# A change to a kernel

A Trainium2 kernel in raw Bass. Each change is traced through the code before it is run; then its result is given, and at the end why.

## The inputs

From the reference program:

~~~python
D_MODEL = 1024
BATCH = 1
SEQ = 1024
DEPTH = 1
DEC_BATCH = 8
DEC_SEQ = 4
PAST_LEN = 4096
PAGE_SIZE = 128
MIX_WIDTH = D_MODEL
NSA_WIDTH = MIX_WIDTH // 2
POOL_WIDTH = MIX_WIDTH - NSA_WIDTH
HEAD_DIM = 64
N_HEADS = NSA_WIDTH // HEAD_DIM
N_KV_HEADS = 2
GROUP = N_HEADS // N_KV_HEADS
ROPE_DIM = HEAD_DIM // 4
ROPE_THETA = 500000.0
CMP_BLOCK = 32
CMP_STRIDE = 16
CMP_HIDDEN = 256
SLC_BLOCK = 64
TOPK_BLOCKS = 16
WINDOW = 512
Q_BLOCK = 128
POOL_WINDOWS = (2, 4, 8, 16)
POOL_GROUP_WIDTH = POOL_WIDTH // len(POOL_WINDOWS)
POOL_STATE = max(POOL_WINDOWS) - 1
D_FF = 2816
RMS_EPS = 1e-6
FORCE_SCORE = 1e4
NEG_INF = -1e30
ATTN_SCALE = HEAD_DIM ** -0.5
KV_WIDTH = 2 * N_KV_HEADS * HEAD_DIM
OFF_KV_CMP = NSA_WIDTH
OFF_KV_SLC = OFF_KV_CMP + KV_WIDTH
OFF_KV_WIN = OFF_KV_SLC + KV_WIDTH
OFF_GATE = OFF_KV_WIN + KV_WIDTH
OFF_POOL = OFF_GATE + 3 * N_HEADS
IN_WIDTH = OFF_POOL + POOL_WIDTH
kernel_name = 'nsa_pool_macaron_hybrid_step'
~~~

The reference program's inputs, by name, type and shape:

~~~text
x_prompt: float32 [1, 1024, 1024]
x_sample: float32 [8, 4, 1024]
cache_kv_cmp: float32 [1, 320, 128, 2, 2, 64]
cache_kv_slc: float32 [1, 320, 128, 2, 2, 64]
page_table: int32 [8, 32]
state_kv_win: float32 [1, 8, 512, 2, 2, 64]
state_pool: float32 [1, 8, 15, 512]
n_ffn1: float32 [1, 1024]
w_ffn1_gate: float32 [1, 1024, 2816]
w_ffn1_up: float32 [1, 1024, 2816]
w_ffn1_down: float32 [1, 2816, 1024]
n_mix: float32 [1, 1024]
w_in: float32 [1, 1024, 1816]
w_cmp_k1: float32 [1, 2048, 256]
w_cmp_k2: float32 [1, 256, 64]
pe_cmp_k: float32 [1, 32, 64]
w_cmp_v1: float32 [1, 2048, 256]
w_cmp_v2: float32 [1, 256, 64]
pe_cmp_v: float32 [1, 32, 64]
w_pool: float32 [1, 4, 128, 128]
pool_scale: float32 [1, 512]
w_out: float32 [1, 1024, 1024]
n_ffn2: float32 [1, 1024]
w_ffn2_gate: float32 [1, 1024, 2816]
w_ffn2_up: float32 [1, 1024, 2816]
w_ffn2_down: float32 [1, 2816, 1024]
n_final: float32 [1024]
~~~

## The kernel

This version passes the check below. Parts that the changes do not touch are left out, as marked.

~~~python
from contextlib import ExitStack
import numpy as np
import concourse.bass as bass
from concourse import mybir
F32 = mybir.dt.float32
F32R = mybir.dt.float32r
I32 = mybir.dt.int32
ACT = mybir.ActivationFunctionType
ALU = mybir.AluOpType
AX = mybir.AxisListType
P = 128
BANK = 512
D_MODEL, SEQ, DEC_BATCH, DEC_SEQ = 1024, 1024, 8, 4
LOWS_AHEAD = 3
PAST_LEN, PAGE, WINDOW = 4096, 128, 512
N_SAMPLE = DEC_BATCH * DEC_SEQ
T = SEQ + N_SAMPLE
CHUNKS = 3
CH = T // CHUNKS
KT = D_MODEL // P
TT = SEQ // P + 1
D_FF = 2816
FT = D_FF // P
HD, N_HEADS, N_KV, GROUP = 64, 8, 2, 4
NSA_WIDTH, POOL_WIDTH, KV_WIDTH = 512, 512, 256
OFF_CMP, OFF_SLC, OFF_WIN, OFF_GATE = 512, 768, 1024, 1280
OFF_POOL = OFF_GATE + 3 * N_HEADS
IN_WIDTH = OFF_POOL + POOL_WIDTH
CMP_STRIDE, CMP_HIDDEN, CMP_BLOCK = 16, 256, 32
SLC_BLOCK = 64
POOL_WINDOWS = (2, 4, 8, 16)
POOL_STATE = 15
# ... lines 33 to 37 left out
        self.sem, self.n = sem, 0
# ... lines 39 to 44 left out
class Mem:
    def __init__(self, nc):
        self.nc, self.serial, self.stage_sems, self.ended_sems = nc, 0, [], []
    def sem(self, name):
        self.stage_sems.append(self.lasting_sem(name))
        return self.stage_sems[-1]
    def lasting_sem(self, name):
        self.serial += 1
        return self.nc.alloc_semaphore(name=f"{name}_{self.serial}")
# ... lines 54 to 62 left out
    def sb(self, stack, name, shape, dt=F32, side=None):
        self.serial += 1
        return stack.enter_context(self.nc.sbuf_tensor(f"{name}_{self.serial}", shape, dt, side=side))
    def ps(self, stack, name, shape=(P, BANK)):
        self.serial += 1
        return stack.enter_context(self.nc.psum_tensor(f"{name}_{self.serial}", list(shape), F32))
def product3(pe, out, w_hi, w_lo, x_hi, x_lo, first, last, onto=False):
# ... lines 70 to 74 left out
class LateNorm:
    def __init__(self, mem, scope, late_scope, K, name, side=None, lasting=False, folded=(), bare=False):
        self.K, self.folded = K, folded
        self.gain = mem.sb(scope, name + "_gain", [P, KT], side=side)
# ... lines 79 to 81 left out
        sem = mem.lasting_sem if lasting else mem.sem
        self.gain_in = sem(name + "_gain_in")
# ... lines 84 to 93 left out
    def load(self, sp, gain):
        sp.dma_start(self.gain[:], gain).then_inc(self.gain_in, 16)
    def square(self, act, xT, c):
        for k in range(0, KT, KT // 2):
            if c:
# ... lines 99 to 107 stand in the diff
        act.wait_ge(self.var_done, c + 1)
        act.activation(self.inv[:, chunk(c)], self.var_of(c), ACT.Sqrt).then_inc(self.root_done, 1)
    def folds(self, c):
# ... lines 111 to 133 left out
    def low(self, dve, xT, h_hi, h_lo, c, ks=range(KT)):
        dve.wait_ge(self.gain_in, 16)
        for k in ks:
            dve.wait_ge(self.hi_done, KT * c + k + 1)
            dve.scalar_tensor_tensor(h_lo[:, k, chunk(c)], xT[:, k, chunk(c)], self.gain[:, k:k + 1],
                                     h_hi[:, k, chunk(c)].bitcast(F32), ALU.mult, ALU.subtract).then_inc(self.lo_done, 1)
# ... lines 140 to 155 left out
class FinishRows:
    def __init__(self, mem, scope, K, xT, gain_row, y_prompt, y_sample):
        self.K, self.xT, self.gain_row, self.targets = K, xT, gain_row, (y_prompt, y_sample)
        self.gain = mem.sb(scope, "fin_gain", [P, D_MODEL])
# ... lines 160 to 162 left out
        self.gain_in, self.turned = mem.sem("fin_gain_in"), mem.sem("fin_turned")
# ... lines 164 to 177 left out
    def load(self, sp):
        sp.dma_start(self.gain[:], self.gain_row.to_broadcast([P, D_MODEL])).then_inc(self.gain_in, 16)
    def store(self, sp, t):
# ... lines 181 to 184 left out
        target = self.targets[0][t * P:t * P + n, :] if t < TT - 1 else self.targets[1]
        sp.dma_start(target, self.y[t][0:n, :]).then_inc(self.out_sem[t], 16)
    def wait_stored(self, sp):
        for sem in self.out_sem:
# ... lines 189 to 223 left out
    def invert_and_left(self, dve, t):
# ... lines 225 to 236 left out
        width = BANK if self.shared(t) else D_MODEL
        dve.scalar_tensor_tensor(y[0:n, 0:width], self.banks[t][0:n, 0:width], inv, self.gain[0:n, 0:width],
                                 ALU.mult, ALU.mult).then_inc(self.left_done, 1)
class TokenNorm:
    def __init__(self, mem, scope, early_scope, name, K, sums, inv):
        self.K, self.sums, self.inv = K, sums, inv
# ... lines 243 to 281 left out
    def take(self, act, i):
        first, last = 4 * P * i, min(4 * P * (i + 1), T)
        act.wait_ge(self.spread_done, min(4 * (i + 1), TT))
        act.activation(self.inv[:, first:last], self.banks[i][:, 0:last - first], ACT.Copy).then_inc(self.taken, 1)
def stage_ffn(nc, mem, K, xT, gain, w_gate, w_up, w_down, name, b_sum, copies=(), copied=None,
              ahead=None, finish=None, prepared=None):
    PAIRS = FT // 2
    KH = KT // 2
# ... lines 290 to 292 left out
    PLAIN_FORMS = (0, 4, 6, 7)
    PLACE_OF = {0: (0, 0), 4: (KH, 0), 5: (KH, 1), 6: (0, 1), 1: (0, 2), 3: (KH, 2)}
    HIGH_ORDER, LOW_ORDER = (1, 2, 3, 6), (2, 1, 3, 6)
    SUM_OF = {1: (0, 1), 2: (1, 2), 3: (0, 3), 5: (1, 4)}
# ... lines 297 to 301 left out
    wd_v = w_down.rearrange("(f p) n -> p f n", p=P)
    def order_of(q):
# ... lines 304 to 311 stand in the diff
        inv = norm.inv
        if finish:
            with ExitStack() as fin_scope:
                gain_row, y_prompt, y_sample, others_stored = finish
                fin = FinishRows(mem, fin_scope, K, xT, gain_row, y_prompt, y_sample)
        w_hi = mem.sb(scope, name + "_w_hi", [P, 4, KH, P], F32R)
# ... lines 318 to 325 left out
        with ExitStack() as landing:
            last_sum = mem.sb(landing, name + "_last_sum", [P, KH, CH])
        last_lo = mem.sb(scope, name + "_last_lo", [P, KH, CH], F32R)
        last_hi = mem.sb(scope, name + "_last_hi", [P, KH, CH], F32R)
        with ExitStack() as after:
            next_sq = mem.sb(after, name + "_next_sq", [P, KT, CH])
# ... lines 332 to 340 stand in the diff
            wd_raw = flat_w[:, 0:2 * D_MODEL].rearrange("p (s n) -> p s n", s=2)
            spare_temp = flat_w[:, 2 * D_MODEL:2 * D_MODEL + CH]
            wd_lo = wd_lo[:, 0:2 * D_MODEL].rearrange("p (s n) -> p s n", s=2)
        else:
            with ExitStack() as landing:
                wd_raw = mem.sb(landing, name + "_wd_raw", [P, 2, D_MODEL])[:]
            wd_lo = mem.sb(scope, name + "_wd_lo", [P, 2, D_MODEL], F32R)[:]
# ... lines 348 to 350 left out
        norm.tmp = above
        doubles = [mem.ps(scope, f"{name}_bank{i}", (P, 2 * BANK)) for i in range(4)]
        singles = [x[:, i * BANK:(i + 1) * BANK] for x in doubles for i in range(2)]
        bank_1, bank_6, bank_5, bank_7, bank_gate, bank_up = [x[:, 0:CH] for x in singles[2:8]]
        down_bank = [x[:, 0:CH] for x in singles[0:4]]
# ... lines 356 to 363 stand in the diff
                                                mem.sem(name + "_b_hi_done"), mem.sem(name + "_b_lo_done"))
        s_hi_done, s_lo_done = mem.sem(name + "_s_hi_done"), mem.sem(name + "_s_lo_done")
# ... lines 366 to 412 left out
        with nc.Block() as block:
            @block.gpsimd
            def _(pool):
                if copies:
                    pool.wait_ge(raw_landed[1][1], 32)
                for target, source in copies:
                    pool.dma_start(target, source).then_inc(copied, 16)
                if finish:
                    pool.wait_ge(fin.gain_in, 16)
# ... lines 422 to 425 left out
            def _(sp):
                def load_half(v, j, k, split):
                    if v:
                        sp.wait_ge(w_lo_done, 8 * v - 16 + split if v > 2 else 4 * v - 3 + 2 * j + k // KH)
                    sp.dma_start(gu_raw[:, j, k:k + KH], (wg_v, wu_v)[j][:, k:k + KH, v, :]).then_inc(
                        raw_landed[j][k // KH], 16)
                def load_raw(v):
                    load_half(v, 0, 0, 4)
                    load_half(v, 0, KH, 6)
                    load_half(v, 1, 0, 7)
                    load_half(v, 1, KH, 8)
                def load_down(q):
# ... lines 438 to 446 stand in the diff
                    if q + 1 < PAIRS:
                        load_raw(2 * q + 2)
                if finish:
                    sp.wait_ge(product_done, event(FT, 0))
                    fin.load(sp)
# ... lines 452 to 456 left out
                if ahead:
# ... lines 458 to 460 left out
                    sp.dma_start(next_load[0], next_load[1]).then_inc(next_landed, 16)
                    sp.wait_ge(next_norm.gain_in, 16)
            @block.scalar
            def _(act):
                def high_w(v, i):
# ... lines 466 to 468 left out
                    else:
                        act.wait_ge(raw_landed[RAW_OF[i][0]][RAW_OF[i][1] // KH], 16 * v + 16)
                    if n >= 4:
                        act.wait_ge(product_done, form_used(n - 4))
                    act.activation(w_hi[:, n % 4], form(i), ACT.Copy).then_inc(w_hi_done, 1)
                def scale(i, c, k0):
                    whole = operand(i)[0]
                    act.wait_ge(norm.gain_in, 16)
# ... lines 477 to 480 left out
                def high_b(i, count):
                    act.wait_ge(b_made, count)
                    whole, high, _ = operand(i)
                    act.activation(high, whole, ACT.Copy).then_inc(b_hi_done, 1)
                def high_s(k0):
                    for k in range(k0, k0 + KH):
                        act.activation(s_hi[:, k], xT[:, k, chunk(2)], ACT.Copy,
                                       scale=norm.gain[:, k:k + 1]).then_inc(s_hi_done, 1)
# ... lines 489 to 491 left out
                def high_a(g, c):
                    act.wait_ge(act_done[c], g + 1)
# ... lines 494 to 503 stand in the diff
                    token_norm.diagonals(act)
                high_s(0)
                high_s(KH)
                if prepared:
                    norm.square(act, xT, 2)
# ... lines 509 to 603 left out
            def _(dve):
                def sum_w(v, i):
                    gate_1, gate_2, up_1, up_2 = gu_raw[:, 0, 0:KH], gu_raw[:, 0, KH:KT], gu_raw[:, 1, 0:KH], gu_raw[:, 1, KH:KT]
                    at, count = SUM_OF[i]
# ... lines 608 to 629 left out
                def low_b(i):
                    whole, high, low = operand(i)
                    dve.wait_ge(b_hi_done, HIGH_ORDER.index(i) + 1)
                    dve.wait_ge(b_made, READ_BY[i])
                    dve.tensor_tensor(low, whole, high.bitcast(F32), ALU.subtract).then_inc(b_lo_done, 1)
# ... lines 635 to 642 left out
                def activate(g, c, up, ready, count):
                    dve.wait_ge(silu_scaled[c], g + 1)
                    dve.wait_ge(ready, count)
                    dve.tensor_tensor(gate_of[c], gate_of[c], up, ALU.mult).then_inc(act_done[c], 1)
# ... lines 647 to 661 left out
                def down_low(q):
                    dve.wait_ge(wd_hi_done, q + 1)
                    dve.tensor_tensor(wd_lo, wd_raw, wd_hi[:].bitcast(F32), ALU.subtract).then_inc(wd_split, 1)
                def first_tile():
# ... lines 666 to 674 stand in the diff
                    low_s(0)
                    low_s(KH)
                    if prepared:
# ... lines 678 to 691 left out
                    if prepared:
                        norm.invert(dve, 2)
                    activate(0, 1, bank_7, product_done, event(0, 4))
                    plain_gate(0, 2, bank_gate, 5)
# ... lines 696 to 701 stand in the diff
                    low_w(1, 7)
                    low_a(0, 2)
                def second_tile():
                    if not prepared:
# ... lines 706 to 838 left out
            def _(pe):
# ... lines 840 to 844 left out
                def strassen(g, i, which, out, opens):
                    if g == 2 and which in LOW_ORDER:
                        pe.wait_ge(b_lo_done, LOW_ORDER.index(which) + 1)
                    _, high, low = operand(which)
# ... lines 849 to 861 left out
                def first_tile():
                    for c in range(CHUNKS):
                        for j, bank in enumerate(((bank_1, bank_5, bank_gate)[c], (bank_6, bank_7, bank_up)[c])):
                            for k in range(KT):
# ... lines 866 to 872 left out
                                high, low = ((s_hi[:, k, :], s_lo[:, k, :]) if c == 2 else
# ... lines 874 to 883 left out
                def second_tile():
                    for slot in range(4):
                        j, half = slot // 2, slot % 2
                        pe.wait_ge(w_lo_done, 4 + slot + 1)
                        for c in (1, 0, 2):
# ... lines 889 to 891 left out
                            for part in range(KH):
                                k = KH * half + part
                                high, low = ((s_hi[:, k, :], s_lo[:, k, :]) if c == 2 else
# ... lines 895 to 989 left out
def stage_compress_prompt(nc, mem, K, packed, w1_first, w1_second, w2, bias, kc_out, vc_out, constants, narrow,
# ... lines 991 to 995 left out
    UNITS = KT // 2
    with ExitStack() as scope:
# ... lines 998 to 1005 left out
        rows = [mem.sb(scope, f"cp_rows{j}", [P, CMP_HIDDEN]) for j in range(2)]
# ... lines 1007 to 1014 left out
        turned, x_hi_done, x_ready = mem.sem("cp_turned"), mem.sem("cp_x_hi_done"), mem.sem("cp_x_ready")
# ... lines 1016 to 1020 left out
        with nc.Block() as block:
# ... lines 1022 to 1085 left out
            def _(pe):
# ... lines 1087 to 1133 left out
                for q in range(UNITS):
                    turn(0, q)
                pe.wait_ge(zeroed, 1)
                hidden_of(0, after_first)
                hidden_of(1, after_second)
# ... lines 1139 to 1145 stand in the diff
    SLOTS = CMP_BLOCK // CMP_STRIDE
# ... lines 1147 to 1152 stand in the diff
    TOTAL = NS * UNITS
    LAST = (NS - 1) * UNITS
    GELU_AFTER, SECOND_AFTER = AHEAD + 1, AHEAD + 2
# ... lines 1156 to 1158 left out
    turn_list, place = [], {}
# ... lines 1160 to 1174 left out
        place[x] = i
        taken_by_dve.append((taken_by_dve[-1] if i else 0) + (x[0] != "x" or x[2] == 0))
    with ExitStack() as scope:
        raw = trunk[:].rearrange("p k t -> p (k t)")[:, 0:2 * ROW].rearrange("p (h n) -> p h n", h=2)
        with ExitStack() as x_scope:
            x_in = [mem.sb(x_scope, f"cs_x_in{i}", [P, D_MODEL]) for i in range(XRING)]
        page_int = mem.sb(scope, "cs_page_int", [N_PAGES, NS], I32)
        page_float = mem.sb(scope, "cs_page_float", [N_PAGES, NS])
# ... lines 1183 to 1189 stand in the diff
        w1_lo = [mem.sb(scope, f"cs_w1_lo{j}", [P, 3, KT, CMP_HIDDEN], F32R) for j in range(2)]
        w2_sb = mem.sb(scope, "cs_w2", [P, 2, NF, HD])
        pe_sb = mem.sb(scope, "cs_pe", [P, 2, SLOTS * KT])
        x = [mem.sb(scope, f"cs_x{i}", [P, 3, WIDTH + 2]) for i in range(RING)]
        x_hi = [mem.sb(scope, f"cs_x_hi{i}", [P, 3, WIDTH + 2], F32R) for i in range(RING)]
        x_lo = [mem.sb(scope, f"cs_x_lo{i}", [P, 3, WIDTH + 2], F32R) for i in range(RING)]
# ... lines 1196 to 1203 stand in the diff
        index_landed, pages_ready = mem.sem("cs_index_landed"), mem.sem("cs_pages_ready")
        rows_done, rows_ready = mem.sem("cs_rows_done"), mem.sem("cs_rows_ready")
        w_landed = [mem.sem(f"cs_w_landed{j}") for j in range(2)]
        pe_landed, w2_landed = mem.sem("cs_pe_landed"), mem.sem("cs_w2_landed")
        raw_landed = [[mem.sem(f"cs_raw_landed{i}{h}") for h in range(2)] for i in range(2)]
        x_landed = [mem.sem(f"cs_x_landed{i}") for i in range(XRING)]
# ... lines 1210 to 1212 left out
        packed_done, turned, turn_taken = mem.sem("cs_packed_done"), mem.sem("cs_turned"), mem.sem("cs_turn_taken")
        x_half_taken, x_squared = mem.sem("cs_x_half_taken"), mem.sem("cs_x_squared")
        odd_done, x_hi_done = mem.sem("cs_odd_done"), mem.sem("cs_x_hi_done")
        diff_lo_done, odd_lo_done = mem.sem("cs_diff_lo_done"), mem.sem("cs_odd_lo_done")
# ... lines 1217 to 1223 stand in the diff
            return tile[:, m, 0:WIDTH].rearrange("p (g n) -> p g n", g=N_KV)
        mem.begin_stage()
        with nc.Block() as block:
            @block.sync
            def _(sp):
                def load_x(t):
                    if t < XRING:
                        sp.wait_ge(turned, place[("c", LAST + KT - 1)] + 1)
                    else:
                        sp.wait_ge(turned, place[("x", t - XRING, 1)] + 1)
                        sp.wait_ge(x_squared, t - XRING + 1)
                    if t < TT - 1:
                        sp.dma_start(x_in[t % XRING][:], x_prompt[t * P:(t + 1) * P, :]).then_inc(x_landed[t % XRING], 16)
                    else:
# ... lines 1238 to 1245 stand in the diff
                for j in range(2):
                    if j == 1:
                        for target, rows in constants:
                            sp.dma_start(target, rows).then_inc(constants_landed, 16)
                        for i in range(2):
                            sp.dma_start(pe_sb[:, i], pe_cols[i]).then_inc(pe_landed, 16)
                        for h in range(2):
                            sp.wait_ge(raw_landed[0][h], 16)
# ... lines 1254 to 1257 left out
                for b in range(NS - 2):
                    save(b)
# ... lines 1260 to 1268 stand in the diff
                    pool.tensor_tensor(whole[j][:, ODD, k0:k1], whole[j][:, 0, k0:k1], whole[j][:, 1, k0:k1],
                                       ALU.add).then_inc(w_summed, 1)
# ... lines 1271 to 1275 left out
                def gather(b, h):
                    if b:
                        pool.wait_ge(packed_done, 4 * b - 1 + h)
                    pool.indirect_dma_start(raw[:, h], None, source,
                                            bass.IndirectOffsetOnAxis(ap=rows_of[:, h, b:b + 1], axis=0)
                                            ).then_inc(raw_landed[b % 2][h], 16)
# ... lines 1282 to 1296 left out
            def _(act):
                def high_w1(j, k0, k1):
                    for m in range(3):
                        last = act.activation(w1_hi[j][:, m, k0:k1], whole[j][:, m, k0:k1], ACT.Copy)
                    last.then_inc(w_hi_done, 1)
                def pack(b, j, h):
                    act.wait_ge(raw_landed[b % 2][h], 16 * (b // 2 + 1))
# ... lines 1304 to 1310 stand in the diff
                    else:
                        act.wait_ge(mm_done, n // KT * (KT - 1) + n % KT + 1)
                def take_odd(n):
                    i, s = place[("c", n)], n % RING
                    act.wait_ge(turned, i + 1)
                    if n >= RING:
                        act.wait_ge(odd_lo_done, n - RING + 1)
                    act.activation(chunks_of(x[s], ODD), both(turn_bank[i % 2])[:, 1], ACT.Copy).then_inc(odd_done, 1)
                def high_x(n):
                    i, s = place[("c", n)], n % RING
                    act.wait_ge(turn_taken, taken_by_dve[i])
                    if n >= RING:
                        read(n - RING)
                    act.activation(x_hi[s][:], x[s][:], ACT.Copy).then_inc(x_hi_done, 1)
                def take_shared(b, j):
                    for f in range(NF):
# ... lines 1327 to 1329 left out
                        act.activation(shared[:, f], sum_bank[f][ODD][:, 0:WIDTH].rearrange("p (g n) -> p g n", g=N_KV),
                                       ACT.Copy).then_inc(shared_done, 1)
                def take_x_half(t):
                    i = place[("x", t, 1)]
                    rows = P if t < TT - 1 else N_SAMPLE
                    act.wait_ge(turned, i + 1)
                    act.activation(trunk[:, 4:8, t * P:t * P + rows],
                                   turn_bank[i % 2][:].rearrange("p (k n) -> p k n", k=4)[:, :, 0:rows],
                                   ACT.Copy).then_inc(x_half_taken, 1)
                def square_x(t):
                    rows = P if t < TT - 1 else N_SAMPLE
                    act.wait_ge(x_landed[t % XRING], 16 * (t // XRING + 1))
# ... lines 1342 to 1381 left out
            def _(dve):
# ... lines 1383 to 1387 left out
                def low_w1(j, k0, k1):
                    for m in range(3):
                        last = dve.tensor_tensor(w1_lo[j][:, m, k0:k1], whole[j][:, m, k0:k1],
                                                 w1_hi[j][:, m, k0:k1].bitcast(F32), ALU.subtract)
                    last.then_inc(w_split, 1)
                def take_chunks(n):
# ... lines 1394 to 1406 left out
                    dve.tensor_tensor(chunks_of(x[s], DIFF_ODD)[:, :, 0:PAIRS - 1], even[:, :, 1:PAIRS],
                                      odd[:, :, 0:PAIRS - 1], ALU.subtract).then_inc(turn_taken, 1)
# ... lines 1409 to 1413 left out
                def take_x(t):
                    i = place[("x", t, 0)]
                    rows = P if t < TT - 1 else N_SAMPLE
                    dve.wait_ge(turned, i + 1)
                    dve.tensor_copy(trunk[:, 0:4, t * P:t * P + rows],
                                    turn_bank[i % 2][:].rearrange("p (k n) -> p k n", k=4)[:, :, 0:rows]
                                    ).then_inc(turn_taken, 1)
                def add(b, j):
                    if 2 * b + j > 0:
                        dve.wait_ge(turned, place[("o", *divmod(2 * b + j - 1, 2))] + 1)
                    for f in range(NF):
# ... lines 1425 to 1432 left out
                        for m in (DIFF_EVEN, DIFF_ODD):
                            dve.wait_ge(sum_done, 3 * (NF * (2 * b + j) + f) + m + 2)
                            dve.tensor_tensor(hidden[:, f].rearrange("p g (n e) -> p e g n", e=2)[:, m],
                                              sum_bank[f][m][:, 0:WIDTH].rearrange("p (g n) -> p g n", g=N_KV),
                                              shared[:, f], ALU.add).then_inc(added, 1)
                def take_out(b, j):
                    i = place[("o", b, j)]
                    dve.wait_ge(turned, i + 1)
# ... lines 1441 to 1447 stand in the diff
                for h in range(2):
                    last = dve.tensor_scalar(rows_of[:, h], sum_bank[0][0][:, 0:NS], chunk_sb[:, h:h + 1], None, ALU.add)
                last.then_inc(rows_ready, 1)
                dve.wait_ge(constants_landed, 16 * len(constants))
                dve.tensor_scalar(pages[:], pages[:], 0, page_limit, ALU.max, ALU.min)
# ... lines 1453 to 1475 left out
            def _(pe):
                def room(i):
                    if i >= 2:
# ... lines 1479 to 1481 left out
                        else:
                            pe.wait_ge(turn_taken, taken_by_dve[i - 2])
                    return turn_bank[i % 2]
                def turn_chunks(n):
                    b, u = divmod(n, UNITS)
                    j, k = divmod(u, KT)
                    bank = room(place[("c", n)])
# ... lines 1489 to 1495 stand in the diff
                    tr.then_inc(turned, 1)
                def turn_x(t, half):
                    bank = room(place[("x", t, half)])
                    n = P if t < TT - 1 else N_SAMPLE
                    if half == 0:
                        pe.wait_ge(x_landed[t % XRING], 16 * (t // XRING + 1))
# ... lines 1502 to 1505 left out
                    tr.then_inc(turned, 1)
                def multiply(n):
                    b, u = divmod(n, UNITS)
                    j, k = divmod(u, KT)
                    s, first, last = n % RING, k == 0, k == KT - 1
# ... lines 1511 to 1515 left out
                    for f in range(NF):
                        for i, m in enumerate((ODD, DIFF_EVEN, DIFF_ODD)):
# ... lines 1518 to 1523 left out
                            width = WIDTH + 2 if b == 0 and m != ODD else WIDTH
# ... lines 1525 to 1561 left out
def stage_project(nc, mem, K, trunk, gain, w_in, z, z_sample, uT, outs, constants, state_pool, w_pool,
# ... lines 1563 to 1567 left out
    for first in range(0, OFF_POOL, QUARTER):
# ... lines 1569 to 1579 left out
    UNITS = [(i, m, c) for i in range(2) for m in range(2) for c in range(CHUNKS)]
    U = len(UNITS)
    UNITS += [(i, t, None) for i in range(2, len(GROUPS)) for t in range(TT)]
    at = {u: n for n, u in enumerate(UNITS)}
# ... lines 1584 to 1588 left out
    NS = DEC_BATCH * POOL_STATE
    maps_behind = {(2, 5): 0, (2, 8): 1, (3, 2): 2, (3, 6): 3}
    with ExitStack() as scope:
        norm.sq, norm.tmp = z[:, 0:KT, OFF_CMP:OFF_CMP + CH], z[:, 1, 864:864 + CH]
# ... lines 1593 to 1610 left out
        w_used, ahead, cmp_stored = mem.sem("in_w_used"), mem.sem("in_ahead"), mem.sem("in_cmp_stored")
# ... lines 1612 to 1617 left out
        landed, turned, rows_taken = mem.sem("pl_landed"), mem.sem("pl_turned"), mem.sem("pl_rows_taken")
# ... lines 1619 to 1627 left out
        with nc.Block() as block:
            @block.sync
            def _(sp):
                def load(i):
                    if i:
                        sp.wait_ge(w_split, KT * i)
                    at_column = 0
                    for start, n in GROUPS[i]:
                        sp.dma_start(w_raw[:, :, at_column:at_column + n],
                                     w_view[:, :, start:start + n]).then_inc(w_landed, 16)
                        at_column += n
# ... lines 1639 to 1657 left out
            def _(pool):
# ... lines 1659 to 1671 left out
                for n, (key, off) in enumerate((("cmp", OFF_CMP), ("slc", OFF_SLC), ("win", OFF_WIN))):
                    pool.wait_ge(rotated, n + 1)
                    pool.wait_ge(z_taken, TAKEN[group_with(off + KV_WIDTH - 1)])
                    first = 0 if key != "win" else (SEQ - WINDOW) // P
# ... lines 1676 to 1685 left out
            def _(act):
                def high(i):
                    n = WIDTHS[i]
                    if i == 0:
                        act.wait_ge(first_landed, 16)
                    else:
                        act.wait_ge(w_landed, LANDED[i])
                    for k in range(KT):
                        if i and k < KT - 1:
                            act.wait_ge(w_used, (KT - 1) * (i - 1) + k + 1)
                        elif i:
                            act.wait_ge(done, last_of[i - 1] + 1)
                        act.activation(w_hi[:, k, 0:n], w_raw[:, k, 0:n], ACT.Copy).then_inc(w_hi_done, 1)
# ... lines 1699 to 1740 left out
                def low(i):
                    n = WIDTHS[i]
                    for k in range(KT):
                        dve.wait_ge(w_hi_done, KT * i + k + 1)
                        dve.tensor_tensor(w_lo[:, k, 0:n], w_raw[:, k, 0:n], w_hi[:, k, 0:n].bitcast(F32),
                                          ALU.subtract).then_inc(w_split, 1)
# ... lines 1747 to 1923 left out
def stage_attend_prompt(nc, mem, K, z, kcp, vcp, mixT, saved_rows, loads_ahead, ahead, rows_out, copied,
# ... lines 1925 to 1934 left out
    RING = 2
# ... lines 1936 to 1960 left out
    at = {x: i for i, x in enumerate(order)}
# ... lines 1962 to 1993 left out
        turn_bank = [mem.ps(scope, f"at_turn_bank{i}") for i in range(2)]
        out_bank = [mem.ps(scope, f"at_out_bank{i}") for i in range(2)]
        kc_step, kc_ready = mem.sem("at_kc_step"), mem.sem("at_kc_ready")
        rows_saved, spread_landed = mem.sem("at_rows_saved"), mem.sem("at_spread_landed")
        dup_ready, turned, hi_done, split = (mem.sem("at_dup_ready"), mem.sem("at_turned"),
                                             mem.sem("at_hi_done"), mem.sem("at_split"))
# ... lines 2000 to 2073 left out
                def high(x):
                    i = at[x]
                    bank = turn_bank[i % 2]
                    act.wait_ge(turned, i + 1)
                    if x[0] == "k":
                        _, _, b, half = x
                        act.activation(kT_hi[:, b, half * BANK:(half + 1) * BANK], bank[:], ACT.Copy).then_inc(hi_done, 1)
                    elif x[0] == "q":
                        act.activation(q_split[:, x[1] % 2], bank[:].rearrange("p (r n) -> p r n", r=GROUP),
                                       ACT.Copy, scale=SCALE).then_inc(hi_done, 1)
                    elif x[0] == "v":
                        v, rows = products[x], rows_of(x)
                        if v >= RING:
                            act.wait_ge(pv_done, v - RING + 1)
                        act.activation(turned_hi[v % RING][0:rows, :], bank[0:rows, :], ACT.Copy).then_inc(hi_done, 1)
                    else:
                        if x[1]:
                            act.wait_ge(rows_saved, 16 * x[1])
                        act.activation(factor_rows[:], bank[0:ROWS, 0:P], ACT.Copy).then_inc(hi_done, 1)
# ... lines 2093 to 2138 left out
                def low(x):
                    i = at[x]
                    bank = turn_bank[i % 2]
                    dve.wait_ge(hi_done, i + 1)
                    if x[0] == "k":
                        _, _, b, half = x
                        out = (slice(None), b, slice(half * BANK, (half + 1) * BANK))
                        dve.tensor_tensor(kT_lo[out], bank[:], kT_hi[out].bitcast(F32), ALU.subtract).then_inc(split, 1)
                    elif x[0] == "q":
                        low_half = q_split[HD:2 * HD, x[1] % 2]
                        dve.scalar_tensor_tensor(
                            low_half, bank[HD:2 * HD, :].rearrange("p (r n) -> p r n", r=GROUP), SCALE,
                            low_half.bitcast(F32), ALU.mult, ALU.subtract).then_inc(split, 1)
                    elif x[0] == "v":
                        v, rows = products[x], rows_of(x)
                        dve.tensor_tensor(turned_lo[v % RING][0:rows, :], bank[0:rows, :],
                                          turned_hi[v % RING][0:rows, :].bitcast(F32), ALU.subtract).then_inc(split, 1)
                        if x in behind:
                            scale(*behind[x])
                    else:
                        dve.engine_nop().then_inc(split, 1)
# ... lines 2160 to 2347 left out
def stage_attend_sample(nc, mem, K, z_s, pages, cache_slc, state_win, kc, vc, gate, win_mask, ahead,
                        ahead_count, mixT, w_out, w_out_raw, w_out_landed, state_ahead, state_ahead_landed, vc_landed,
                        mask_landed):
    NP = PAST_LEN // PAGE
    HB = 2
    RQ = DEC_BATCH // HB
# ... lines 2354 to 2357 left out
    GP = BANK // P
    KG = NP // GP
    RING = 4
# ... lines 2361 to 2365 left out
    STEPS = ([("w", 0, None)] + [("p", 0, g) for g in range(5)] + [("w", 1, None)]
# ... lines 2367 to 2373 left out
    UNITS = [2 if kind == "w" else 1 for kind, _, _ in STEPS]
# ... lines 2375 to 2407 left out
        out_rows = [mem.sb(scope, f"as_out_rows{h}", [P, P]) for h in range(HB)]
# ... lines 2409 to 2819 left out
def stage_out_project(nc, mem, K, trunk, x_saved, w_out, w_raw_all, w_landed, mix_hi, mix_lo, norm, gain,
# ... lines 2821 to 2825 left out
    with ExitStack() as scope:
# ... lines 2827 to 2830 left out
        norm.sq = spare[:, 0:KT * CH].rearrange("p (k n) -> p k n", k=KT)
        norm.tmp = spare[:, KT * CH:(KT + 1) * CH]
# ... lines 2833 to 2839 left out
        with nc.Block() as block:
# ... lines 2841 to 2861 left out
            def _(act):
                def high(m):
                    act.wait_ge(w_landed[m % AHEAD], 16 * (m // AHEAD + 1))
                    act.activation(w_hi[m][:], w_raw[m % AHEAD], ACT.Copy).then_inc(w_hi_done, 1)
# ... lines 2866 to 2887 left out
            def _(dve):
                def low(m):
                    dve.wait_ge(w_hi_done, m + 1)
                    dve.tensor_tensor(w_lo[m][:], w_raw[m % AHEAD], w_hi[m][:].bitcast(F32),
                                      ALU.subtract).then_inc(w_split, 1)
# ... lines 2893 to 2955 left out
def stage_copy(nc, mem, pairs):
    copied = mem.sem("copied")
    with nc.Block() as block:
        @block.sync
        def _(sp):
            for target, source in pairs:
                sp.dma_start(target, source).then_inc(copied, 16)
            sp.wait_ge(copied, 16 * len(pairs))
def trunk_step(nc, x_prompt, x_sample, cache_cmp, cache_slc, page_table, state_win, state_pool,
# ... lines 2965 to 2971 left out
    kc_saved = nc.dram_tensor("kc_saved", [P, DEC_BATCH, PAST_LEN // CMP_STRIDE], F32).ap()
    vc_saved = nc.dram_tensor("vc_saved", [P, DEC_BATCH, 2, P], F32).ap()
# ... lines 2974 to 2980 left out
    with ExitStack() as whole:
        mem = Mem(nc)
        K = {"ident": mem.sb(whole, "ident", [P, P]), "ones": mem.sb(whole, "ones", [P, P])}
        pages = mem.sb(whole, "pages", [1, DEC_BATCH * n_pages], I32)
# ... lines 2985 to 2995 stand in the diff
                         state_win[0, b].rearrange("t c g d -> t (c g d)")[DEC_SEQ:WINDOW, :]) for b in range(DEC_BATCH)]
        state_copies.append((new_pool_sample[0, :, 0:POOL_STATE - DEC_SEQ, :], state_pool[0, :, DEC_SEQ:POOL_STATE, :]))
        states_copied = mem.lasting_sem("states_copied")
        projection = whole.enter_context(ExitStack())
        h_hi = mem.sb(projection, "in_h_hi", [P, KT, T], F32R, side="right")
        with ExitStack() as landing:
            f1_b_sum = mem.sb(landing, "f1_b_sum", [P, KT, T], side="right")
        h_lo = mem.sb(projection, "in_h_lo", [P, KT, T], F32R, side="right")
        in_norm = LateNorm(mem, projection, projection, K, "in", "right", True, (0,))
        with ExitStack() as landing:
            f1_wd_lo = mem.sb(landing, "f1_wd_lo", [P, KT * OFF_POOL // 4], F32R, side="right")
        in_w_raw = mem.sb(projection, "in_w_raw", [P, KT, OFF_POOL // 4], side="right")
        in_first_landed = mem.lasting_sem("in_first_landed")
# ... lines 3009 to 3016 stand in the diff
            with ExitStack() as scope_z:
                z = mem.sb(scope_z, "z", [P, TT, OFF_POOL])
                kcp = mem.sb(scope_z, "kcp", [P, SEQ // CMP_STRIDE])
                vcp = mem.sb(scope_z, "vcp", [P, P])
                for name, width in (("ident16", P), ("diagonal", P), ("edge", P), ("blocks", 120)):
                    K[name] = mem.sb(scope_z, name, [P, width], BF16)
                K["has_block"] = mem.sb(scope_z, "has_block", [P, 1])
                with ExitStack() as scope:
                    uT = mem.sb(scope, "uT", [P, 4, T])
                    packed = uT[:].rearrange("p k t -> p (k t)")[:, 0:CMP_STRIDE * KV_WIDTH].rearrange(
                        "p (j g s d) -> p j g s d", j=2, g=N_KV, s=CMP_STRIDE)
                    packed = [packed[:, j] for j in range(2)]
                    w1_ahead = trunk[:, 0:4, :].rearrange("p k t -> p (k t)")[:, 0:2 * KT * CMP_HIDDEN].rearrange(
                        "p (s k f) -> p s k f", s=CMP_BLOCK // CMP_STRIDE, k=KT)
                    with ExitStack() as inner:
                        for name, shape in (("cos", [P, TT, 8]), ("sin", [P, TT, 8]), ("inv_count", [P, 4, 16])):
                            K[name] = mem.sb(inner, name, shape)
                        constants = [(K["cos"][:], c_cos), (K["sin"][:], c_sin), (K["inv_count"][:], c_inv_count)]
# ... lines 3035 to 3052 left out
                gate = mem.sb(late, "gate", [P, 2, 3], side="right")
# ... lines 3054 to 3092 left out
            f2_landed = [[mem.lasting_sem(f"f2_{matrix}_landed{h}") for h in range(2)] for matrix in ("gate", "up")]
# ... lines 3094 to 3099 left out
        stage_ffn(nc, mem, K, trunk, n_ffn2, w2_gate[0], w2_up[0], w2_down[0], "f2", f2_b_sum,
                  prepared=(f2_h_hi, f2_h_lo, f2_norm, f2_gu_raw, f2_landed),
# ... lines 3102 to 3159 left out
        args.append(nc.dram_tensor(name, a.shape, mybir.dt.from_np(a.dtype), kind="ExternalInput").ap())
    for i, shape in enumerate(_OUTS):
# ... lines 3162 to 3165 left out
~~~

## The check

Each version is built for the chip and then run in the instruction-level simulator with its race detector on. The run must end, and the outputs must be finite and agree with the reference within bounds. A version can fail by a data race, a semaphore race, a deadlock, NaN or inf, wrong values, a read of memory that it has not written, or a refusal by the build. The simulator fills memory that was never written with NaN and refuses most reads of bytes that still belong to an earlier tile.

## Change 1, to the kernel above

~~~diff
--- before.py
+++ after.py
@@ -99,9 +99,9 @@
                 act.wait_ge(self.sum_done, 2 * c if c - 1 in self.folded else 2 * c - 1 + (k > 0))
             act.activation(self.sq[:, k:k + KT // 2], xT[:, k:k + KT // 2, chunk(c)],
                            ACT.Square).then_inc(self.sq_done, 1)
-    def high(self, act, xT, h_hi, c):
+    def high(self, act, xT, h_hi, c, ks=range(KT)):
         act.wait_ge(self.gain_in, 16)
-        for k in range(KT):
+        for k in ks:
             act.activation(h_hi[:, k, chunk(c)], xT[:, k, chunk(c)], ACT.Copy,
                            scale=self.gain[:, k:k + 1]).then_inc(self.hi_done, 1)
     def root(self, act, c):
@@ -304,8 +304,8 @@
         return (1, 0, 2) if q < PAIRS - 1 else (0, 1, 2)
     with ExitStack() as scope:
         if ahead:
-            h_hi, h_lo, next_norm, next_gain, next_w, wd_lo, next_load, next_landed, token_sums = ahead
-            norm = LateNorm(mem, scope, scope, K, name, bare=True)
+            h_hi, h_lo, next_norm, next_gain, next_w, wd_lo, next_load, next_landed, token_sums, first = ahead
+            norm, gu_raw, w_sum, first_landed, rows_saved = first
             norm.inv, norm.var = next_norm.inv, next_norm.var
         else:
             h_hi, h_lo, norm, gu_raw, first_landed = prepared
@@ -332,9 +332,8 @@
         s_hi = mem.sb(scope, name + "_s_hi", [P, KT, CH], F32R)
         s_lo = mem.sb(scope, name + "_s_lo", [P, KT, CH], F32R)
         wd_hi = mem.sb(scope, name + "_wd_hi", [P, 2, D_MODEL], F32R)
-        w_sum = mem.sb(scope, name + "_w_sum", [P, 2, KH, P])
-        if not prepared:
-            gu_raw = mem.sb(scope, name + "_gu_raw", [P, 2, KT, P])
+        if prepared:
+            w_sum = mem.sb(scope, name + "_w_sum", [P, 2, KH, P])
         spare_temp = None
         if ahead:
             flat_w = next_w[:].rearrange("p k n -> p (k n)")
@@ -356,8 +355,7 @@
         sum_bank = singles[0]
         if ahead:
             token_norm.banks = (singles[0], singles[1], singles[0])
-        raw_landed = first_landed if prepared else [[mem.sem(f"{name}_{matrix}_landed{h}") for h in range(2)]
-                                                    for matrix in ("gate", "up")]
+        raw_landed = first_landed
         w_summed, w_hi_done, w_lo_done = (mem.sem(name + "_w_summed"), mem.sem(name + "_w_hi_done"),
                                           mem.sem(name + "_w_lo_done"))
         scaled, b_made, b_hi_done, b_lo_done = (mem.sem(name + "_scaled"), mem.sem(name + "_b_made"),
@@ -438,9 +436,6 @@
                     if q:
                         sp.wait_ge(down_done, DOWNS * q)
                     sp.dma_start(wd_raw, wd_v[:, 2 * q:2 * q + 2, :]).then_inc(wd_landed, 16)
-                if not prepared:
-                    norm.load(sp, gain)
-                    load_raw(0)
                 for q in range(PAIRS):
                     load_down(q)
                     load_raw(2 * q + 1)
@@ -494,10 +489,10 @@
                     if g >= 2:
                         act.wait_ge(down_done, DOWNS * (g // 2))
                     act.activation(a_hi[:, g % 2, chunk(c)], gate_of[c], ACT.Copy).then_inc(a_hi_done[c], 1)
-                if not prepared:
-                    norm.high(act, xT, h_hi, 0)
-                for i in PLAIN_FORMS:
+                for n, i in enumerate(PLAIN_FORMS):
                     high_w(0, i)
+                    if not prepared and n < 2:
+                        norm.high(act, xT, h_hi, 0, range(KH * n, KH * n + KH))
                 if not prepared:
                     token_norm.root(act)
                     norm.high(act, xT, h_hi, 1)
@@ -666,9 +661,10 @@
                     dve.wait_ge(norm.gain_in, 16)
                     if not prepared:
                         token_norm.mean_square(dve)
-                        norm.low(dve, xT, h_hi, h_lo, 0)
-                    for i in PLAIN_FORMS:
+                    for n, i in enumerate(PLAIN_FORMS):
                         low_w(0, i)
+                        if not prepared and n < 2:
+                            norm.low(dve, xT, h_hi, h_lo, 0, range(KH * n, KH * n + KH))
                     if not prepared:
                         token_norm.invert(dve)
                         norm.low(dve, xT, h_hi, h_lo, 1)
@@ -696,6 +692,8 @@
                     low_a(0, 1)
                     low_w(1, 0)
                     low_w(1, 4)
+                    if not prepared:
+                        dve.wait_ge(rows_saved, 32 * (DEC_BATCH // 2))
                     rescale(0, 2)
                     activate(0, 2, bank_up, product_done, event(0, 6))
                     low_w(1, 6)
@@ -1139,7 +1137,8 @@
                 flip(1)
                 second(1)
 def stage_compress_sample(nc, mem, K, page_rows, spread, chunk_of, source, w1, w2, pe_cols, bias, kc_saved, vc_saved,
-                          constants, trunk, x_prompt, x_sample, pages, page_limit, token_sums):
+                          constants, trunk, x_prompt, x_sample, pages, page_limit, token_sums,
+                          first_packed, out_rows, last_saved, next_loads):
     NS, N_CHUNKS = DEC_BATCH, PAST_LEN // CMP_STRIDE
     PAIRS = N_CHUNKS // 2
     WIDTH = N_KV * PAIRS
@@ -1147,6 +1146,7 @@
     NF = CMP_HIDDEN // P
     UNITS = 2 * KT
     RING, AHEAD, XRING = 3, 2, 4
+    OUT = PAST_LEN // CMP_STRIDE + 2 * P
     ROW = CMP_STRIDE * KV_WIDTH
     N_PAGES = PAST_LEN // PAGE
     DIFF_EVEN, DIFF_ODD, ODD = 0, 1, 2
@@ -1183,7 +1183,7 @@
         spread_sb = mem.sb(scope, "cs_spread", [N_PAGES, P])
         chunk_sb = mem.sb(scope, "cs_chunk", [P, 2])
         rows_of = mem.sb(scope, "cs_rows_of", [P, 2, NS], I32)
-        packed = [mem.sb(scope, f"cs_packed{i}", [P, N_KV, CMP_STRIDE, HD]) for i in range(4)]
+        packed = [first_packed] + [mem.sb(scope, f"cs_packed{i}", [P, N_KV, CMP_STRIDE, HD])[:] for i in range(1, 4)]
         w1_hi = [mem.sb(scope, f"cs_w1_hi{j}", [P, 3, KT, CMP_HIDDEN], F32R) for j in range(2)]
         with ExitStack() as landing:
             whole = [mem.sb(landing, f"cs_w1_whole{j}", [P, 3, KT, CMP_HIDDEN]) for j in range(2)]
@@ -1196,8 +1196,8 @@
         shared = mem.sb(scope, "cs_shared", [P, NF, N_KV, PAIRS])
         hidden = mem.sb(scope, "cs_hidden", [P, NF, N_KV, N_CHUNKS])
         squares = mem.sb(scope, "cs_squares", [P, D_MODEL])
-        kc_out = [mem.sb(scope, f"cs_kc{i}", [P, N_CHUNKS]) for i in range(2)]
-        vc_out = [mem.sb(scope, f"cs_vc{i}", [P, 2 * P]) for i in range(2)]
+        kc_out, vc_out = [[out_rows[:, at + i * OUT:at + i * OUT + width] for i in range(2)]
+                          for at, width in ((0, N_CHUNKS), (N_CHUNKS, 2 * P))]
         turn_bank = [mem.ps(scope, f"cs_turn{i}") for i in range(2)]
         sum_bank = [[mem.ps(scope, f"cs_sum{f}{m}") for m in range(3)] for f in range(NF)]
         constants_landed = mem.sem("cs_constants_landed")
@@ -1217,7 +1217,7 @@
         mm_done, sum_done = mem.sem("cs_mm_done"), mem.sem("cs_sum_done")
         shared_done = mem.sem("cs_shared_done")
         added, gelu_done = mem.sem("cs_added"), mem.sem("cs_gelu_done")
-        saved = [mem.sem(f"cs_saved{i}") for i in range(2)]
+        saved = [mem.sem("cs_saved"), last_saved]
         def both(bank):
             return bank[:].rearrange("p (g e n) -> p e g n", e=2, g=N_KV)
         def chunks_of(tile, m):
@@ -1238,8 +1238,8 @@
                         sp.dma_start(x_in[t % XRING][0:N_SAMPLE, :], x_sample).then_inc(x_landed[t % XRING], 16)
                 def save(b):
                     sp.wait_ge(turn_taken, taken_by_dve[place[("o", b, 1)]])
-                    sp.dma_start(kc_saved[:, b, :], kc_out[b % 2][:]).then_inc(saved[b % 2], 16)
-                    sp.dma_start(vc_saved[:, b].rearrange("p t n -> p (t n)"), vc_out[b % 2][:]).then_inc(saved[b % 2], 16)
+                    sp.dma_start(kc_saved[:, b, :], kc_out[b % 2]).then_inc(saved[b % 2], 16)
+                    sp.dma_start(vc_saved[:, b].rearrange("p t n -> p (t n)"), vc_out[b % 2]).then_inc(saved[b % 2], 16)
                 sp.dma_start(page_int[:], page_rows).then_inc(index_landed, 16)
                 sp.dma_start(spread_sb[:], spread).then_inc(index_landed, 16)
                 sp.dma_start(chunk_sb[:], chunk_of).then_inc(index_landed, 16)
@@ -1260,9 +1260,12 @@
                 save(NS - 2)
                 for t in range(TT):
                     load_x(t)
+                    if t == XRING - 1:
+                        sp.wait_ge(turned, place[("c", LAST + KT - 1)] + 1)
+                        for target, rows, landed in next_loads:
+                            sp.dma_start(target, rows).then_inc(landed, 16)
                 save(NS - 1)
-                for i in range(2):
-                    sp.wait_ge(saved[i], 32 * (NS // 2))
+                sp.wait_ge(saved[0], 32 * (NS // 2))
             @block.gpsimd
             def _(pool):
                 def sum_w1(j, k0, k1):
@@ -1304,7 +1307,7 @@
                     if b:
                         act.wait_ge(turned, place[("c", UNITS * (b - 1) + KT * j + KT - 1)] + 1)
                     rows = raw[:, h].rearrange("p (s j g d) -> p j g s d", s=CMP_STRIDE, j=2, g=N_KV)
-                    act.activation(packed[2 * j + h][:], rows[:, j], ACT.Copy).then_inc(packed_done, 1)
+                    act.activation(packed[2 * j + h], rows[:, j], ACT.Copy).then_inc(packed_done, 1)
                 def read(n):
                     if n % KT == KT - 1:
                         act.wait_ge(sum_done, 3 * NF * (n // KT + 1))
@@ -1441,7 +1444,7 @@
                     if b >= 2:
                         dve.wait_ge(saved[b % 2], 32 * (b // 2))
                     out = kc_out[b % 2] if j == 0 else vc_out[b % 2]
-                    dve.tensor_copy(out[:], turn_bank[i % 2][:, 0:N_CHUNKS]).then_inc(turn_taken, 1)
+                    dve.tensor_copy(out, turn_bank[i % 2][:, 0:N_CHUNKS]).then_inc(turn_taken, 1)
                 dve.wait_ge(index_landed, 48)
                 dve.tensor_copy(page_float[:], page_int[:]).then_inc(pages_ready, 1)
                 dve.wait_ge(rows_done, 1)
@@ -1489,7 +1492,7 @@
                     if k == 0:
                         pe.wait_ge(packed_done, 4 * b + 2 * j + 2)
                     for h in range(2):
-                        rows = packed[2 * j + h][:].rearrange("p g (k s) d -> p g k (s d)", s=2)
+                        rows = packed[2 * j + h].rearrange("p g (k s) d -> p g k (s d)", s=2)
                         for g in range(N_KV):
                             at = (2 * g + h) * PAIRS
                             tr = pe.transpose(bank[:, at:at + PAIRS], rows[:, g, k, :], K["ident"][:])
@@ -2985,11 +2988,24 @@
         cmp_bias = mem.sb(whole, "cmp_bias", [P, 2 * CMP_HIDDEN // P])
         trunk = mem.sb(whole, "trunk", [P, KT, T])
         token_sums = mem.sb(whole, "token_sums", [P, TT])
+        first = whole.enter_context(ExitStack())
+        f1_norm = LateNorm(mem, first, first, K, "f1", lasting=True, bare=True)
+        f1_gu_raw = mem.sb(first, "f1_gu_raw", [P, 2, KT, P])
+        f1_w_sum = mem.sb(first, "f1_w_sum", [P, 2, KT // 2, P])
+        f1_landed = [[mem.lasting_sem(f"f1_{matrix}_landed{h}") for h in range(2)] for matrix in ("gate", "up")]
+        rows_saved = mem.lasting_sem("cs_last_saved")
+        f1_loads = [(f1_norm.gain[:], n_ffn1, f1_norm.gain_in)]
+        f1_loads += [(f1_gu_raw[:, j, 4 * h:4 * h + 4],
+                      w[0].rearrange("(k p) (f n) -> p k f n", p=P, n=P)[:, 4 * h:4 * h + 4, 0, :], f1_landed[j][h])
+                     for j, w in enumerate((w1_gate, w1_up)) for h in range(2)]
         stage_compress_sample(nc, mem, K, page_columns, c_spread, c_chunk_of,
                               cache_cmp[0].rearrange("a (c s) k g d -> (a c) (s k g d)", s=CMP_STRIDE), *cmp_weights, cmp_bias, kc_saved, vc_saved,
                               [(K["ident"][:], c_ident), (K["ones"][:], c_ones), (pages[:], page_table)],
                               trunk, x_prompt[0], x_sample.rearrange("b t n -> (b t) n"), pages,
-                              cache_slc.shape[1] - 1, token_sums)
+                              cache_slc.shape[1] - 1, token_sums,
+                              f1_gu_raw[:].rearrange("p j k n -> p (j k n)").rearrange(
+                                  "p (g s d) -> p g s d", g=N_KV, s=CMP_STRIDE),
+                              f1_w_sum[:].rearrange("p i k n -> p (i k n)"), rows_saved, f1_loads)
         mem.end_stage()
         win_rows = WINDOW - DEC_SEQ
         state_copies = [(new_win_sample[0, b].rearrange("t c g d -> t (c g d)")[0:win_rows, :],
@@ -3009,8 +3025,10 @@
         first_w = (in_w_raw[:, :, 0:POOL_WIDTH // 2],
                    w_in[0].rearrange("(k p) n -> p k n", p=P)[:, :, OFF_POOL:OFF_POOL + POOL_WIDTH // 2])
         stage_ffn(nc, mem, K, trunk, n_ffn1, w1_gate[0], w1_up[0], w1_down[0], "f1", f1_b_sum,
-                  state_copies, states_copied, (h_hi, h_lo, in_norm, n_mix, in_w_raw, f1_wd_lo, first_w, in_first_landed, token_sums))
+                  state_copies, states_copied, (h_hi, h_lo, in_norm, n_mix, in_w_raw, f1_wd_lo, first_w, in_first_landed, token_sums,
+                   (f1_norm, f1_gu_raw, f1_w_sum, f1_landed, rows_saved)))
         mem.end_stage()
+        first.close()
         ahead, rows_copied = mem.lasting_sem("loaded_ahead"), mem.lasting_sem("rows_copied")
         with ExitStack() as mixer, ExitStack() as late:
             z_sample = mem.sb(mixer, "z_sample", [P, OFF_POOL])
~~~

### Trace

1. Hunks in order.
   - `high` takes `ks`.
   - `stage_ffn` takes `norm, gu_raw, w_sum, first_landed, rows_saved` from `ahead`. `w_sum` is allocated inside only when `prepared`, and `gu_raw` never.
   - `raw_landed = first_landed` in both cases.
   - `norm.load` and `load_raw(0)` leave the SP queue.
   - ACT and DVE interleave the plain weight forms with the halves of `high` and `low` of chunk 0.
   - DVE gains `dve.wait_ge(rows_saved, 32 * (DEC_BATCH // 2))`.
   - `stage_compress_sample` gets four arguments. `packed[0]` becomes `first_packed`, and `packed[1..3]` stay local.
   - `kc_out`/`vc_out` become slices of `out_rows`, and `saved[1]` becomes `last_saved`.
   - `next_loads` are issued after `load_x(3)`, and the end wait covers only `saved[0]`.
   - Some `[:]` are dropped.
   - `trunk_step` allocates `first`, with `f1_norm`, `f1_gu_raw`, `f1_w_sum`, `f1_landed`, `rows_saved` and `f1_loads`. It closes `first` after the f1 stage.

2. `ks` ranges. With KH = 4, n = 0 gives range(0, 4) and n = 1 gives range(4, 8). `hi_done` therefore counts 1..8 in k order, and `low` waits `KT * c + k + 1` = 1..8. ACT order is w(0,0), k 0-3, w(0,4), k 4-7, w(0,6), w(0,7). DVE order is low_w(0,0), low 0-3, low_w(0,4), low 4-7, and so on. Each DVE wait names an ACT instruction at the same place in its order, and chunk 0 needs only the gain and `trunk`. No cycle arises in these lines.

3. Who fills `gu_raw` and the gain? The removed `load_raw(0)` issued four halves, each adding 16 to `raw_landed[j][h]`. `f1_loads` adds 16 to each `f1_landed[j][h]` once, with target `f1_gu_raw[:, j, 4*h:4*h+4]` and source `[:, 4*h:4*h+4, 0, :]`, both [128, 4, 128]. ACT waits `16 * v + 16` = 16 for v = 0, which still matches. The gain adds 16 to `f1_norm.gain_in`, and both `high` and DVE wait 16. These semaphores are made by `lasting_sem` or under `lasting=True`, so they are not on the stage list. The writers hold.

4. `w_sum` as output rows. OUT = 256 + 256 = 512, so kc0 is 0..255, vc0 256..511, kc1 512..767 and vc1 768..1023. The tile has 2·4·128 = 1024 elements, so it fits exactly. Odd batches 1, 3, 5 and 7 add 32 each to `last_saved`, giving 128, and DVE waits 32·4 = 128. The even half is waited by SP through `saved[0]` ≥ 128. `sum_w` runs on DVE. The printed first-tile lines name only plain forms, and the wait comes before `rescale(0, 2)`; the first `sum_w` call itself is in lines left out. The printed counts agree.

5. Does loading `f1_gu_raw` overwrite `packed[0]` too early? `packed[2*j + h]` is read by `turn_chunks` with j = 0, h = 0. SP waits `turned` ≥ `place[("c", LAST + KT - 1)] + 1`, the last j = 0 unit of batch 7. The increment sits on the last transpose of the unit, and the Trainium skill's TensorE page has matmuls completing in program order, so all j = 0 reads are over. ACT's last pack of slot 0 precedes them through `packed_done`. That new access is ordered.

6. What did moving `packed[0]` do to the addresses around it? `x_in` is allocated in `x_scope`, which closes before `page_int`, so the next tiles reuse its bytes.
   - `x_in` is 4 tiles of 1024 fp32: 4096 B each, 16384 B per partition in all.
   - The tiles that follow are `page_int` (32 B), `page_float` (32 B), `spread_sb` (512 B), `chunk_sb` (8 B) and `rows_of` (64 B): 648 B, or 672 B if each is rounded up to 32.
   - After those come the packed tiles, each 2·16·64·4 = 8192 B.

7. Before the change, with 672 as the base, `packed[0]` was 672..8863 and `packed[1]` 8864..17055. The four `x_in` tiles (0..16383) covered only the small tiles and `packed[0]`, `packed[1]`, both j = 0. The wait in `load_x` for t < XRING, `turned` ≥ `place[("c", LAST + KT - 1)] + 1`, was written for exactly that: it proves j = 0 is finished.

8. After the change `first_packed` lives in `first`, outside this scope, and the list allocates i = 1, 2, 3. `packed[1]` is 672..8863 and `packed[2]` 8864..17055. `x_in[2]` is 8192..12287 and `x_in[3]` 12288..16383. So `x_in[2]` overlaps `packed[2]` over 8864..12287, and `x_in[3]` lies wholly inside it. The 648 B base changes only the edges. `packed[2]` is j = 1, h = 0.

9. Is there another wait that orders these? `packed[2]` is read by `turn_chunks(n)` for n = LAST + 8 .. LAST + 15 (u = 8..15, so j = 1, k = 0..7). The `load_x(2)` wait ends with n = LAST + 7, and the condition is unchanged in the diff. `load_x(0)` and `load_x(1)` wait on the same value. `save(NS - 2)` before them waits for the output of batch 6, which says nothing of batch 7's j = 1 transposes. On the PE side, unit LAST + 8 waits `packed_done` ≥ 4·7 + 2 + 2 = 32, which counts ACT packs and not x loads. `x_landed` is waited only in `turn_x`. So the DMA into `x_in[2]`, `x_in[3]` and the PE reads of `packed[2]` in the first of these units have no order in either direction.

10. Could ACT's `pack(7, 1, 0)` write also be unordered with the DMA? It waits `turned` for batch 6's j = 1. SP has no wait on `packed_done`, so this write is not ordered before the DMA by the printed lines either. Both pairs are conflicts.

11. Could the left-out lines 1160 to 1174 place j = 1 of batch 7 before LAST + 7 in the list? The order of `turned` follows that list, whose body is not printed. `multiply` uses n in order with k = 0 first and k = 7 last, and the existing wait names LAST + KT - 1 as the end of j = 0. A reordering of that sort has no support in these lines.

12. Remaining places. `first.close()` follows `end_stage`, and the tiles printed as allocated since then carry side "right" or belong to the closed stage, so stack order on the left holds. The dropped `[:]` act on slices that are already access patterns. The new `sp.wait_ge` before `next_loads` repeats a condition already met.

13. Weighing. The semaphore counts and the deliberate aliases close, but the unstated overlay of `x_in` over the packed tiles has shifted by one tile. The x loads of tokens 256..511 are expected to hit `packed[2]` while PE still has its transposes to do. The missing order exists on every schedule. Wrong values, or a refused read of bytes held by another tile, could follow from it, but the unordered write and read come first. The forecast is a data race in the compress-sample stage.

Verdict before the run: it fails with a data race (chance of passing: 4 in 100).

### Result

The version failed with a data race.

~~~text
RaceCondition: Single-core race (core 0)
WRITE(cs_x_in2_27) without proper synchronization with prior op READ(cs_packed2_35) which is PE instruction #2690, but this WRITE is only synchronized with PE instructions through #2671. The current op is SDMA packets on HWDGE queue of SP (qSPDynamicHW) engines 0,1,2,3,4,5,6,7,8,9,10,11,12,13,14,15 (#28 on engine 0).
Prior Instruction I-5959 :  PE Matmult wait:S[cs_packed_done_88]>=32 out=[dt.float32@cs_turn0_57_set:[[512, 128], [1, 128]]] in=[dt.float32@ident_1_set:[[128, 128], [1, 128]], dt.float32@cs_packed2_35_set:[[2048, 128], [1, 128]]] start_tensor_calc=True stop_tensor_calc=True is_transpose=True tile_size=(128, 128) tile_position=(0, 0) 
Current Instruction I-92 :  SP DMACopy wait:S[cs_turned_89]>=134 out=[dt.float32@cs_x_in2_27_set:[[1024, 128], [1, 1024]]] in=[dt.float32@in_x_prompt_dram_set+262144:[[1024, 128], [1, 1024]]] queue=qSPDynamicHW mode=Copy oob_is_err=True cce_op=AluOpType.bypass single_packet=False ant_dge_precooked=True  update:S[cs_x_landed2_80]+=16
~~~

## Trying a fix

Steps 8 and 9 found it: `x_in[2]` (cs_x_in2) overwrites `packed[2]` (cs_packed2) while SP's `turned` >= 134 covers PE only through #2671, not reader #2690. Repair: put slots 2 and 3 in finished `first_packed`, delaying `next_loads`; a later x wait could deadlock.

~~~diff
--- before.py
+++ after.py
@@ -1178,5 +1178,6 @@
         raw = trunk[:].rearrange("p k t -> p (k t)")[:, 0:2 * ROW].rearrange("p (h n) -> p h n", h=2)
         with ExitStack() as x_scope:
-            x_in = [mem.sb(x_scope, f"cs_x_in{i}", [P, D_MODEL]) for i in range(XRING)]
+            x_in = [mem.sb(x_scope, f"cs_x_in{i}", [P, D_MODEL]) for i in range(2)]
+        x_in += [first_packed[:, i].rearrange("p s d -> p (s d)") for i in range(2)]
         page_int = mem.sb(scope, "cs_page_int", [N_PAGES, NS], I32)
         page_float = mem.sb(scope, "cs_page_float", [N_PAGES, NS])
@@ -1234,5 +1235,5 @@
                         sp.wait_ge(x_squared, t - XRING + 1)
                     if t < TT - 1:
-                        sp.dma_start(x_in[t % XRING][:], x_prompt[t * P:(t + 1) * P, :]).then_inc(x_landed[t % XRING], 16)
+                        sp.dma_start(x_in[t % XRING][0:P, :], x_prompt[t * P:(t + 1) * P, :]).then_inc(x_landed[t % XRING], 16)
                     else:
                         sp.dma_start(x_in[t % XRING][0:N_SAMPLE, :], x_sample).then_inc(x_landed[t % XRING], 16)
@@ -1261,6 +1262,7 @@
                 for t in range(TT):
                     load_x(t)
-                    if t == XRING - 1:
-                        sp.wait_ge(turned, place[("c", LAST + KT - 1)] + 1)
+                    if t == TT - 1:
+                        sp.wait_ge(turned, place[("x", t - 1, 1)] + 1)
+                        sp.wait_ge(x_squared, t)
                         for target, rows, landed in next_loads:
                             sp.dma_start(target, rows).then_inc(landed, 16)
~~~

Two remaining `x_in` tiles take 8192 B, below `packed[2]` at 8864 even with the padded base. Slots 2 and 3 reuse 8192 B whose readers `turned` has covered. `next_loads` then waits for tile 7's second turn and eight squares, so both slots are free; the last x load is already issued, so no cycle is expected. No space is added. The risks are left-out uses of `x_in` that need a tensor handle, and a hidden second fault in the f1 stage. Chance of passing: 82 in 100.

The patched version passed the check.

The run confirms that giving slots 2 and 3 the bytes of `first_packed` closes the race, and that `next_loads` behind tile 7 builds no deadlock; the patched version was not run on a chip. It cures the fault. The weights and the gain are now issued after `load_x(8)` and the waits for tile 7 instead of after `load_x(3)`, still before the f1 stage. The weights share the bytes of slots 2 and 3 and need those waits; the gain shares no bytes with `x_in` and does not. That a later x wait could deadlock rested on the left-out turn list and was not tested.

## Why change 1 failed

The rule comes from the code: a wait protects an overlay only if it covers the last uses of the tiles that lie under the overlay. Before the change those were small tiles and the j = 0 tiles `packed[0]` and `packed[1]`, whose last reads the wait in `load_x` covers. Results on a chip could be wrong: the Trainium skill calls unsynchronised access to the same memory a real hazard, and x rows could replace packed rows before they are transposed.

The trace in hindsight. The real cause was reached. Step 8 decided it, by re-adding the addresses after the move, with step 9 showing that the wait stops at j = 0. Step 9's 32 for `packed_done` and step 13's tokens from 256 agree with the message.

Step 9's "`x_landed` is waited only in `turn_x`" is false as written: `square_x` on ACT waits it too, with `act.wait_ge(x_landed[t % XRING], 16 * (t // XRING + 1))`. The load is still not ordered after the transposes, since a wait for the load's end does not hold the load back until the transposes are done.

Step 10's "Both pairs are conflicts" is unsupported: whether ACT's pack of j = 1 precedes the load depends on ACT's program order and on `room`, both partly left out. The message names only the PE read.

Step 11 rested on the left-out list, and the message bears it out: the j = 1 read comes after the covered PE instructions. Step 4 left the first `sum_w` call open; the patched version keeps the `w_sum` alias and passed.

To carry over. When a change shifts the tiles of a scope whose start reuses the bytes of a closed scope, add up their new addresses. Then check that the waits guarding the overlay together still cover the last use, read or write, of every tile that now lies there.
